# A change to a kernel

A Trainium2 kernel in raw Bass. Each change is traced through the code before it is run; then its result is given, and at the end why.

## The inputs

From the reference program:

~~~python
D_MODEL = 1024
BATCH = 1
SEQ = 2048
DEPTH = 2
DEC_BATCH = 1
DEC_SEQ = 64
PAST_LEN = 1024
CHUNK = 64
N_MIXERS = 2
E_A = D_MODEL
CONV_W = 31
CONV_STATE = CONV_W - 1
E_B = 2 * D_MODEL
H_B = 8
DH_B = E_B // H_B
SGU_CHUNK = 128
EPS = 1e-6
N_A = (DEPTH + 1) // 2
N_B = DEPTH // 2
kernel_name = "chunk_causal_conformer_gmlp_hybrid_step"
_drawn_inputs = setup_inputs
def setup_inputs(seed: int = 0) -> dict:
    key = jax.random.key(seed)
    ks = jax.random.split(key, 20)
    f32 = jnp.float32
    n = jax.random.normal
    return {
        "x_prompt": n(ks[0], (BATCH, SEQ, D_MODEL), f32),
        "x_sample": n(ks[1], (DEC_BATCH, DEC_SEQ, D_MODEL), f32),
        "state_conv": n(ks[2], (N_A, DEC_BATCH, CONV_STATE, E_A), f32) * 0.5,
        "pre_norm_g": 1.0 + 0.02 * n(ks[3], (DEPTH, D_MODEL), f32),
        "post_norm_g": 1.0 + 0.02 * n(ks[4], (DEPTH, D_MODEL), f32),
        "a_w_in": n(ks[5], (N_A, D_MODEL, 3 * E_A), f32) * D_MODEL ** -0.5,
        "a_conv_w": n(ks[6], (N_A, CONV_W, E_A), f32) * CONV_W ** -0.5,
        "a_conv_b": 0.02 * n(ks[7], (N_A, E_A), f32),
        "a_ln_g": 1.0 + 0.02 * n(ks[8], (N_A, E_A), f32),
        "a_ln_b": 0.02 * n(ks[9], (N_A, E_A), f32),
        "a_w_out": n(ks[10], (N_A, E_A, D_MODEL), f32) * E_A ** -0.5,
        "b_w_in": n(ks[11], (N_B, D_MODEL, 3 * E_B), f32) * D_MODEL ** -0.5,
        "b_ln_g": 1.0 + 0.02 * n(ks[12], (N_B, E_B), f32),
        "b_ln_b": 0.02 * n(ks[13], (N_B, E_B), f32),
        "b_w_s": n(ks[14], (N_B, H_B, SGU_CHUNK, SGU_CHUNK), f32) * SGU_CHUNK ** -0.5,
        "b_s_bias": 1.0 + 0.02 * n(ks[15], (N_B, H_B, SGU_CHUNK), f32),
        "b_w_out": n(ks[16], (N_B, E_B, D_MODEL), f32) * E_B ** -0.5,
    }
def setup_inputs(seed=0):
    import zlib
    import numpy as np
    out = dict(_drawn_inputs(seed))
    spreads = {}
    factors = {'post_norm_g': 2.692,
     'a_ln_g': 2.868,
     'a_ln_b': 3.126,
     'b_ln_g': 2.904,
     'b_ln_b': 2.776,
     'b_s_bias': 6.014}
    for name, (base, spread) in spreads.items():
        noise = np.random.default_rng([zlib.crc32(name.encode()), seed]).standard_normal(out[name].shape)
        drawn = base * np.exp(spread * noise) if base else spread * noise
        out[name] = __import__('jax').numpy.asarray(drawn.astype(out[name].dtype))
    for name, factor in factors.items():
        out[name] = (out[name] * factor).astype(out[name].dtype)
    return out
~~~

## The kernel

This version passes the check below. Parts that the changes do not touch are left out, as marked.

~~~python
from contextlib import ExitStack
import concourse.bass as bass
from concourse import mybir
P = 128
D = 1024
EA = 1024
EB = 2048
N_PROMPT, N_SAMPLE = 2048, 64
NT = N_PROMPT + N_SAMPLE
TAPS = 31
EVEN, ODD = 16, 15
HIST = TAPS - 1
# ... lines 13 to 32 left out
VW = 512
NQ = EB // VW
TH = tuple(w // 2 for w in WIDTH)
NG = (1, 2)
GW = tuple(t // n for t, n in zip(TH, NG))
SUBS = tuple(KB * n for n in NG)
KH = KD // 2
LEFT = {"M1": "A11", "M2": "A12", "M3": "S4", "M4": "A22", "M5": "S1", "M6": "S2", "M7": "S3"}
RIGHT = {"M1": "B11", "M2": "B21", "M3": "B22", "M4": "T4", "M5": "T1", "M6": "T2", "M7": "T3"}
SLOTS = (("T3", "B11", "T2", "T1", "B21"), ("T3", "B11", "T2", "B21", "T1"))
SPLITS = (slice(0, 2), slice(2, 5), "B22", "T4")
SUMS = ("T3", "T2", "T1", "T4")
K_ORDER = (tuple(range(KB)), (5, 0, 1, 2, 3, 4, 6, 7) + tuple(range(8, KB)))
EARLY = 14
# ... lines 47 to 53 left out
def conv_plan():
    room = [(("A", n), 6 if n < 6 else 12 if n < BY_VECTOR else 13 if n < 44 else 9) for n in range(4, 2 * UNITS_A - 2)]
    room += [(("O", i), 3) for i in range(8)]
    room += [(("V", q, i), 3 if q == 0 else 5) for q in range(NQ - 1) for i in range(8)]
    room += [(("U", j, part), 3 if part == 1 else 4) for j in range(1, KB - 1) for part in range(3)]
# ... lines 59 to 70 left out
def build(nc, x, x_t, wa_in, wa_out, wb_v, wb_uz, wb_out, hist, conv_w, chan_par, pre_g, post_g, b_gb, ws_t, s_bias,
# ... lines 72 to 83 left out
    with ctx:
# ... lines 85 to 118 left out
        vbs = g("vbs", [P, len(TILES[1]), NQ, 6])
# ... lines 120 to 152 left out
        for i, (at, end) in enumerate(((r1_at, r2_at), (r2_at, c_at))):
# ... lines 154 to 173 left out
        Wh, Wl, raw = [], [], []
        for i in range(3):
# ... lines 176 to 178 left out
            raw.append(Region(at, top)(f"raw{i}", [P, KD, P]))
# ... lines 180 to 222 left out
        QW = at(w_at, "QW", [P, len(SLOTS[0]), 2, KH * P], f32r)
        QWr = at(w_at, "QWr", [P, len(SLOTS[0]), 2, KH * P])
        B12r, B22r, T4r, QBh, QBl = at(w_at + 20480, "B12r", [P, KH * P]), [], [], [], []
        for h, (b22, t4, b22_raw, t4_raw) in enumerate(((r1_at + 49152, r1_at + 53248, r1_at + 59392, m_at + 17920),
                                                        (r1_at + 46080, r1_at + 58880, r1_at + 30464, c_at + 17408))):
            QBh.append({n: at(o, f"{n}h{h}", [P, KH * P], f32r) for n, o in (("B22", b22), ("T4", t4))})
            QBl.append({n: at(o + 2048, f"{n}l{h}", [P, KH * P], f32r) for n, o in (("B22", b22), ("T4", t4))})
            B22r.append([at(w_at + 22528, f"B22r{h}0", [P, KH * P]), at(b22_raw, f"B22r{h}1", [P, KH * P])])
            T4r.append(at(t4_raw, f"T4r{h}", [P, KH * P]))
# ... lines 232 to 236 left out
        for h, sums in enumerate(((("S1", r1_at, r1_at + 8192), ("S2", r1_at + 32768, r1_at + 40960),
                                   ("S3", r1_at + 16384, r1_at + 24576)),
                                  (("S1", r1_at + 8704, r1_at), ("S2", c_at, r1_at + 32768),
                                   ("S3", r1_at + 17408, r1_at + 50176)))):
            hi, lo = {}, {}
            for i in range(2):
                for k in range(2):
                    part = (slice(None), slice(k * KH, (k + 1) * KH), slice(i * TH[h], (i + 1) * TH[h]))
                    hi[f"A{i + 1}{k + 1}"], lo[f"A{i + 1}{k + 1}"] = HBh[h][part], HBl[h][part]
            for n, hi_at, lo_at in sums:
                hi[n] = at(hi_at, f"{n}h{h}", [P, KH, TH[h]], f32r)[:, :, :]
                lo[n] = at(lo_at, f"{n}l{h}", [P, KH, TH[h]], f32r)[:, :, :]
            hi["S4"], lo["S4"] = hi["A21"], lo["A21"]
            QAh.append(hi)
            QAl.append(lo)
        all_k = slice(0, KH)
        SR = [{"S1": [(all_k, at(r1_at + 8192, "S1r0", [P, KH, TH[0]])[:, :, :])],
               "S2": [(all_k, at(r1_at + 40960, "S2r0", [P, KH, TH[0]])[:, :, :])],
               "S3": [(all_k, at(e_at, "S3r0", [P, KH, TH[0]])[:, :, :])],
               "S4": [(all_k, at(r2_at + KD * WIDTH[0] * 4, "S4r0", [P, KD, WIDTH[0]])[:, 0:KH, TH[0]:])]},
              {"S1": [(all_k, at(r1_at, "S1r1", [P, KH, TH[1]])[:, :, :])],
               "S2": [(all_k, at(r1_at + 32768, "S2r1", [P, KH, TH[1]])[:, :, :])],
               "S3": [(slice(0, 3), at(r1_at + 41472, "S3ra", [P, 3, TH[1]])[:, :, :]),
                      (slice(3, 4), at(m_at + 10240, "S3rb", [P, 1, TH[1]])[:, :, :])],
               "S4": [(all_k, at(c_at + 8704, "S4r1", [P, KH, TH[1]])[:, :, :])]}]
# ... lines 262 to 267 left out
        s7h = [at(hi, f"s7h{i}", [P, KB, P], f32r) for i, (hi, lo) in enumerate(s7_at)]
        s7l = [at(lo, f"s7l{i}", [P, KB, P], f32r) for i, (hi, lo) in enumerate(s7_at)]
        st7 = [at(lo, f"st7{i}", [P, KB, P]) for i, (hi, lo) in enumerate(s7_at)]
        x7 = [at(o, f"x7{i}", [P, D]) for i, o in enumerate((w_at + 16384, w_at + 20480))]
# ... lines 272 to 311 left out
        u_hi, u_lo, u_mm, u_gel, u_silu, u_mu, u_mz = (sem(f"u_{n}") for n in
            ("hi", "lo", "mm", "gel", "silu", "mu", "mz"))
        u_ws, u_mask, u_rsmm, u_rsb, u_sbb = (sem(f"u_{n}") for n in ("ws", "mask", "rsmm", "rsb", "sbb"))
        u_ldv, u_gb, u_sub, u_vn, u_vom, u_vo, u_add, u_mix, u_mev, u_sst, u_vst = (sem(f"u_{n}") for n in
            ("ldv", "gb", "sub", "vn", "vom", "vo", "add", "mix", "mev", "sst", "vst"))
        q_raw, q_sum, q_copy, q_add, q_s, q_shi, q_slo = (sem(f"q_{n}") for n in
            ("raw", "sum", "copy", "add", "s", "shi", "slo"))
# ... lines 319 to 323 left out
        b_ldp, b_sh, b_sl, b_left = (sem(f"b_{n}") for n in ("ldp", "sh", "sl", "left"))
# ... lines 325 to 344 left out
            a_pos[n, c] = len(a_free)
            a_free.append((kind, count[kind]))
        def a_end(n):
            return a_pos[n, NCH[n // UNITS_A] - 1] + 1
        def a_turned(n):
            return BY_VECTOR + 2 * (n - BY_VECTOR + 1)
        a_done = {"sig": a_sig, "prod": a_prod, "zs": a_zs}
        A_BANKS = 6
        def a_count(n, c):
            return a_free[a_pos[n, c]][1]
        def c_stored(b):
            return 16 * min(b + 1, JA) + 32 * max(b + 1 - JA, 0)
        def wo_arrived(h, k):
            return w_raw[k], 16 * (4 * h + 1)
        def v_arrived(h, q, k):
            return w_raw[KD * (q % 2) + k], 16 * (4 * h + q // 2 + 2 if q % 2 == 0 else 3 * h + q // 2 + 1)
        def wb_arrived(h, k):
            return w_raw[k], 16 * (4 * h + 4 if k < KD else 3 * h + 3)
        MIX = 6
        def quad_order(h):
            last = SUBS[h] - 1
# ... lines 366 to 377 stand in the diff
        q_order = [quad_order(h) for h in range(2)]
        q_pos = [{p: i + 1 for i, p in enumerate(p for p in order if p[0][0] == "M")} for order in q_order]
        def q_last(h, j):
            return NG[h] * (j + 1) - 1
        def q_mm(h, m, sub):
            return len(q_pos[0]) * h + q_pos[h][m, sub]
        def q_split(h, b, j):
            i = SPLITS.index(b) if b in SPLITS else 0 if SLOTS[h].index(b) < 2 else 1
            return len(SPLITS) * (KB * h + j) + i + 1
        def q_summed(h, b, j):
            return len(SUMS) * (KB * h + j) + SUMS.index(b) + 1
        def q_arrived(h, b, j):
            return (u_raw + [q_raw])[("B11", "B21", "B12", "B22").index(b)], 16 * (KB * h + j + 1)
        def q_copied(h, step, sub):
            return 3 * (SUBS[0] * h + sub) + 1 + (("ab", "m7", "bc") if sub else ("ab", "bc", "m7")).index(step)
        def q_added(h, c, sub):
            return 2 * (SUBS[0] * h + sub) + 1 + ("C22", "C21").index(c)
        def q_gel(h, c, sub):
            n = SUBS[h]
            pair = (("C21", -1), ("C11", 0)) if h == 0 else (("C11", 0), ("C21", -1))
            order = [("C11", 0)] + [(c, i + d) for i in range(1, n) for c, d in pair] + [("C21", n - 1)]
            return 2 * SUBS[0] * h + 1 + order.index((c, sub))
        def q_silu(h, c, sub):
            return 2 * (SUBS[0] * h + sub) + 1 + ("C22", "C12").index(c)
        def q_gated(h, part, j):
            return 2 * (KB * h + j) + part + 1
        def q_cols(h, part, sub):
            c0 = TH[h] * part + GW[h] * (sub % NG[h])
            return slice(c0, c0 + GW[h])
        ADDED = [[("S1a", 0), ("S1b", 0), ("S1c", 0), ("S2a", 0), ("S2b", 0)]
# ... lines 408 to 418 stand in the diff
            return NQ * len(TILES[0]) * h + len(TILES[h]) * q + i
        def v_bank(h, q, i):
            return v_banks[h][(len(TILES[h]) * q + i) % 8]
        def v_last(h, b):
            last = max(i for i in range(NQ * len(TILES[h])) if v_banks[h][i % 8] == b)
            return v_index(h, 0, 0) + last + 1
        V_TILES = tuple(NQ * len(TILES[h]) for h in range(2))
        V_DONE = (V_TILES[0], V_TILES[0] + V_TILES[1])
        def v_stored(h):
            return [16 * sum(1 for u in range(V_DONE[h]) if u % 5 == s) for s in range(5)]
        def half_of(t):
            return 0 if t < 8 else 1
        def n1_whole(t):
            if t >= TURNED:
                return xc[t % 2][:, :, 0:rows(t)]
            return banks(4 if t % 2 else 6).rearrange("p (k n) -> p k n", k=KD)[:, :, 0:rows(t)]
        def in_half(h_tile, t):
            o = t * P - ORG[half_of(t)]
            return h_tile[:, :, o:o + rows(t)]
        def rows_of(dram, t):
            return dram[t * P:t * P + rows(t), :]
# ... lines 440 to 451 left out
        def b_split(t, part=1):
            i = t - TILES[half_of(t)][0]
            if half_of(t) == 0 and part == 0 and i < 2:
                return 2 - i
            return 10 * half_of(t) + (i + 3 if i >= 2 else 2 * part + i + 1)
# ... lines 457 to 466 left out
        def low_half(t):
            return slice(rows(t), 2 * rows(t))
# ... lines 469 to 474 left out
        def _(sp):
# ... lines 476 to 487 left out
            def a_load(n):
                if n >= 3:
                    sp.wait_ge(a_mm, a_end(n - 3))
                sp.dma_start(kp(raw[n % 3]), wa_in[n % UNITS_A, :, :]).then_inc(a_raw[n % 3], 16)
# ... lines 492 to 559 left out
            def v_load(h, q):
                s = NQ * h + q
# ... lines 562 to 569 left out
            def q_load(h, b, j):
                if j > 0:
                    if b == "B12":
                        sp.wait_ge(q_sum, q_summed(h, "T3", j - 1))
                    if b == "B11":
                        sp.wait_ge(u_mm, q_mm(h, "M1", q_last(h, j - 1)))
                    if b == "B21":
                        sp.wait_ge(u_mm, q_mm(h, "M2", q_last(h, j - 1)))
# ... lines 578 to 582 left out
                sp.dma_start(q_raw_of(h, b, j), wb_uz[2 * j + m, :, k * KH * P:(k + 1) * KH * P])\
# ... lines 584 to 586 left out
            def v_stage(h):
# ... lines 588 to 598 left out
                for q in range(NQ):
                    if 2 <= q + 1 < NQ:
# ... lines 601 to 604 left out
            def vt_load(h, j):
                c0, first = slice(j * P, (j + 1) * P), TILES[h][0]
                if j == 0:
                    sp.wait_ge(v_bn, V_DONE[h])
                    for s, v in enumerate(v_stored(h)):
# ... lines 610 to 620 left out
            def wb_load(h, i):
                k, last = K_ORDER[h][i], SUBS[h] - 1
                if h == 0 and k == 0:
                    sp.wait_ge(u_mm, q_mm(h, "M5", last))
                if h == 0 and k == 6:
                    sp.wait_ge(u_mm, q_mm(h, "M4", last))
# ... lines 627 to 629 left out
                if h == 1 and k == 5:
                    sp.wait_ge(u_mm, q_mm(h, "M7", last))
                if h == 1 and k == 0:
                    sp.wait_ge(u_mm, q_mm(h, "M5", last))
                if h == 1 and k == 6:
                    sp.wait_ge(u_mm, q_mm(h, "M4", last))
                    sp.wait_ge(u_mu, q_gated(h, 1, KB - 1))
                sp.dma_start(b_raw(h, i), wb_out[k * P:(k + 1) * P, :]).then_inc(w_raw[k], 16)
            def s_load(t, part=1):
                h, i = half_of(t), t - TILES[half_of(t)][0]
                ks, done = slice(0, KB), s7_landed(t)[0]
                if in_parts(t) and part == 0:
                    ks = slice(0, EARLY)
# ... lines 643 to 645 left out
                    else:
                        sp.wait_ge(u_mm, q_mm(h, "M6" if i else "M7", SUBS[h] - 1))
                if in_parts(t) and part == 1:
                    ks, done = slice(EARLY, KB), b_ldp
# ... lines 650 to 656 left out
                sp.dma_start(st7[s7_slot(t)][:, ks, 0:rows(t)], s_d[t, :, ks, 0:rows(t)]).then_inc(done, 16)
# ... lines 658 to 661 left out
            def q_stage(h):
                vt_load(h, 0)
                if h == 0:
                    sp.wait_ge(q_slo, s_split(h, "S3"))
                    sbb_load(h)
                for j in range(KB):
# ... lines 668 to 671 left out
                    if h == 0:
                        for part in range(3):
                            c_loads(("U", j, part))
# ... lines 675 to 767 left out
        def _(pool):
# ... lines 769 to 776 left out
            def a_low(n):
                pool.wait_ge(a_hi, n + 1)
                pool.wait_ge(a_lo, n)
                nc.gpsimd.tensor_tensor(kp(Wl[n % 3]), kp(raw[n % 3]), kp(Wh[n % 3]).bitcast(fp32), ALU.subtract)\
# ... lines 781 to 784 left out
            def n1_rsqrt(t):
                pool.wait_ge(n1_sq, t + 1)
                s = slice(t, t + 1)
# ... lines 788 to 828 left out
            def v_stage(h):
                first, n = TILES[h][0], len(TILES[h])
                for q in range(NQ):
# ... lines 832 to 839 left out
                s = slice(first, first + n)
# ... lines 841 to 848 left out
            def q_add_ahead(h, b, j):
                if b == "T3":
# ... lines 851 to 853 left out
                    pool.wait_ge(u_mm, q_mm(h, "M7", q_last(h, j - 1)))
                    one_in, two_in, op = "B22", "B12", ALU.subtract
                else:
                    pool.wait_ge(*q_arrived(h, "B11", j))
                    pool.wait_ge(q_sum, q_summed(h, "T3", j))
                    pool.wait_ge(u_mm, q_mm(h, "M6", q_last(h, j - 1)))
                    one_in, two_in, op = "T3", "B11", ALU.add
                nc.gpsimd.tensor_tensor(q_raw_of(h, b, j), q_raw_of(h, one_in, j), q_raw_of(h, two_in, j), op)\
                    .then_inc(q_sum, 1)
            def u_stage(h):
                for j in range(KB):
                    if h == 0 and 0 < j < KB - 1:
                        q_add_ahead(h, "T3", j + 1)
                        q_add_ahead(h, "T2", j + 1)
                    if j >= 1:
                        s_store(h, j - 1)
                    if h == 1:
                        pool.wait_ge(u_vo, j + 1)
                        nc.gpsimd.dma_start(v_out[:, j * P:(j + 1) * P], vo[:, :]).then_inc(u_vst, 16)
                        if j + 1 < KB:
                            q_add_ahead(h, "T3", j + 1)
                            q_add_ahead(h, "T2", j + 1)
                    if h == 0:
                        for part in range(3):
                            y_stores(("U", j, part))
                s_store(h, KB - 1)
            def b_end_rsqrt(t):
                n, s = rows(t), slice(t % 2, t % 2 + 1)
# ... lines 882 to 892 left out
            def b_stage(h):
                for i, t in enumerate(TILES[h]):
# ... lines 895 to 942 left out
        def _(act):
# ... lines 944 to 957 left out
            def a_high(n):
                act.wait_ge(a_raw[n % 3], 16 * (n // 3 + 1))
                nc.scalar.activation(kp(Wh[n % 3]), kp(raw[n % 3]), ACT.Copy).then_inc(a_hi, 1)
# ... lines 961 to 1042 left out
            def v_high(h, q, k):
                s = NQ * h + q
                act.wait_ge(*v_arrived(h, q, k))
                nc.scalar.activation(Vh[s % 2][:, k, :], rawv[s % 2][:, k, :], ACT.Copy).then_inc(v_hi, 1)
            def v_stage(h):
                first, n = TILES[h][0], len(TILES[h])
                last = first + n - 1
                o_square(last)
                for k in range(3, 5):
                    v_high(h, 0, k)
                n2_square(last)
                n2_high(last - 1)
                for k in range(5, 7):
                    v_high(h, 0, k)
                n2_high(last)
                v_high(h, 0, 7)
                for q in range(NQ):
                    for i in range(n):
                        if q + 1 < NQ and i < KD:
                            v_high(h, q + 1, i)
                        if q + 1 == NQ and i == 2:
                            q_high(h, SPLITS[0], 0)
# ... lines 1065 to 1072 stand in the diff
                            act.wait_ge(u_sst, 16 * KB)
                        if u >= 5:
                            act.wait_ge(v_bn, u - 4)
                            act.wait_ge(v_st[u % 5], 16 * (u // 5))
                        if first + i == TAIL:
                            nc.scalar.activation(vb[u % 5][0:m, :], PS[low_half(TAIL), v_bank(h, q, i), :], ACT.Copy)\
                                .then_inc(t_copy, 1)
                            act.wait_ge(t_sum, q + 2)
                        nc.scalar.activation(vb[u % 5][0:m, :], PS[0:m, v_bank(h, q, i), :], ACT.Gelu).then_inc(v_gel, 1)
            def v_norm(j):
                act.wait_ge(u_ldv, 16 * (j + 1))
                act.wait_ge(v_neg, 1)
                for i in range(8):
                    b = vt[:, i, :]
                    last = nc.scalar.activation(b, b, ACT.Identity, scale=vrs[:, i:i + 1], bias=vneg[:, i:i + 1])
                last.then_inc(u_vn, 1)
            def q_high(h, b, j):
                if b == SPLITS[0]:
                    act.wait_ge(q_sum, q_summed(h, "T3", j))
                    act.wait_ge(*q_arrived(h, "B11", j))
                elif b == SPLITS[1]:
                    act.wait_ge(q_sum, q_summed(h, "T1", j))
                    act.wait_ge(*q_arrived(h, "B21", j))
                elif b == "B22":
                    act.wait_ge(*q_arrived(h, b, j))
                else:
                    act.wait_ge(q_sum, q_summed(h, b, j))
                if b in SPLITS[0:2]:
                    out, raw = QW[:, b, 0, :], QWr[:, b, 1, :]
                else:
                    out, raw = QBh[h][b][:, :], q_raw_of(h, b, j)
                    if j > 0:
                        act.wait_ge(u_mm, q_mm(h, {"B22": "M3", "T4": "M4"}[b], q_last(h, j - 1)))
                    else:
                        act.wait_ge(v_mm, V_DONE[h])
                        if h == 1:
# ... lines 1109 to 1119 stand in the diff
                if sub < 2:
                    act.wait_ge(v_gel, v_last(h, 1 + sub))
                else:
                    act.wait_ge(q_add, q_added(h, "C21", sub - 2))
                nc.scalar.activation(PS[:, 1 + sub % 2, 0:GW[h]], PS[:, 0, 0:GW[h]], ACT.Copy).then_inc(q_copy, 1)
            def copy_bc(h, sub):
                act.wait_ge(u_mm, q_mm(h, "M6", sub))
                if sub == 0:
                    act.wait_ge(v_gel, v_last(h, 3))
                else:
                    act.wait_ge(u_silu, q_silu(h, "C12", sub - 1))
                nc.scalar.activation(PS[:, 3, 0:GW[h]], PS[:, 1 + sub % 2, 0:GW[h]], ACT.Copy).then_inc(q_copy, 1)
            def copy_m7(h, sub):
                act.wait_ge(u_mm, q_mm(h, "M7", sub))
                if sub >= 2:
                    act.wait_ge(q_add, q_added(h, "C21", sub - 2))
                nc.scalar.activation(m7[h][sub % 2][:, :], PS[:, 4, 0:GW[h]], ACT.Copy).then_inc(q_copy, 1)
            def gelu_11(h, sub):
                j = sub // NG[h]
                act.wait_ge(u_mm, q_mm(h, "M2", sub))
                if j > 0:
# ... lines 1141 to 1147 left out
                nc.scalar.activation(c, c, ACT.Gelu).then_inc(u_gel, 1)
            def silu_22(h, sub):
                act.wait_ge(q_add, q_added(h, "C22", sub))
                c = sz[:, q_cols(h, 1, sub)]
                nc.scalar.activation(c, c, ACT.Silu).then_inc(u_silu, 1)
            def silu_12(h, sub):
                j = sub // NG[h]
                act.wait_ge(u_mm, q_mm(h, "M3", sub))
                if j > 0:
                    act.wait_ge(u_mz, KB * h + j)
                if sub == 0:
                    act.wait_ge(v_bn, V_DONE[h])
                    for s, v in enumerate(v_stored(h)):
                        act.wait_ge(v_st[s], v)
                nc.scalar.activation(sz[:, q_cols(h, 0, sub)], PS[:, 3, 0:GW[h]], ACT.Silu).then_inc(u_silu, 1)
            def q_stage(h):
                last = SUBS[h] - 1
                if h == 1:
                    copy_ab(h, 0)
                s_high(h, "S3", slice(0, 1))
                if h == 0:
# ... lines 1169 to 1175 stand in the diff
                    q_high(h, "T4", 0)
                    v_norm(0)
                    gelu_11(h, 0)
                    copy_m7(h, 0)
                    q_high(h, SPLITS[0], 1)
                    s_high(h, "S4")
                else:
                    s_high(h, "S4")
                    copy_m7(h, 0)
                    gelu_11(h, 0)
                    q_high(h, "B22", 0)
                    q_high(h, "T4", 0)
                for sub in range(1, last + 1):
                    j, first = sub // NG[h], sub % NG[h] == 0
                    silu_22(h, sub - 1)
                    if first:
                        q_high(h, SPLITS[1], j)
                    copy_ab(h, sub)
                    copy_m7(h, sub)
                    if h == 0:
                        v_norm(j)
# ... lines 1197 to 1209 left out
                            b_high(h, 0)
                        t_high(TILES[h][0], 0)
                    gelu_11(h, sub)
                    if h == 1:
                        gelu_21(h, sub - 1)
                for i in range(h, 4):
                    b_high(h, i)
                if h == 1:
                    t_high(TILES[h][1], 0)
                silu_22(h, last)
                silu_12(h, last)
                gelu_21(h, last)
            def b_high(h, i):
                k = K_ORDER[h][i]
                act.wait_ge(*wb_arrived(h, k))
                if i == AHEAD[0]:
                    act.wait_ge(u_mm, q_mm(h, "M4", SUBS[h] - 1))
                nc.scalar.activation(Wbh[k // 8][:, k % 8, :], b_raw(h, i), ACT.Copy).then_inc(b_hi, 1)
            def t_high(t, part=1):
                h, i = half_of(t), t - TILES[half_of(t)][0]
                ks = slice(0, KB)
                if in_parts(t) and part == 0:
                    ks = slice(0, EARLY)
                    if i == 0:
                        act.wait_ge(u_mm, q_mm(h, ("M5", "M2")[h], SUBS[h] - 1))
                if in_parts(t) and part == 1:
                    ks = slice(EARLY, KB)
                    act.wait_ge(b_ldp, 32 * (h + 1))
                else:
                    act.wait_ge(*s7_landed(t))
                if i >= 3:
                    act.wait_ge(o_main, s7_before(t))
                n, s = rows(t), s7_slot(t)
                nc.scalar.activation(s7h[s][:, ks, 0:n], st7[s][:, ks, 0:n], ACT.Copy).then_inc(b_sh, 1)
            def b_square(t):
                act.wait_ge(o_main, bi(t) + 1)
                if t > TILES[half_of(t)][0]:
                    act.wait_ge(o_sq, bi(t))
                if t > TILES[half_of(t)][0] + 1:
                    act.wait_ge(o_r2, bi(t) - 1)
                n, s, b = rows(t), t % 2, b_pair(t)
                square_mean(t7b[0:n, :], banks(b)[0:n, :], ss7[0:n, s:s + 1], o_sq)
            def b_end_squares(t):
                n, s, b = rows(t), t % 2, b_pair(t)
                act.wait_ge(o_main, bi(t) + 1)
                act.wait_ge(o_sq, bi(t))
                act.wait_ge(o_r2, bi(t) - 1)
                nc.scalar.activation(t7b[0:n, 0:512], PS[low_half(t), b, :], ACT.Copy).then_inc(t_copy, 1)
                act.wait_ge(t_sum, NQ + 2)
# ... lines 1259 to 1261 left out
                act.wait_ge(t_sum, NQ + 3)
# ... lines 1263 to 1320 left out
        def _(dve):
# ... lines 1322 to 1346 left out
            def a_low(n):
# ... lines 1348 to 1350 left out
                split_low(kp(Wl[n % 3]), kp(raw[n % 3]), kp(Wh[n % 3]), a_lo)
# ... lines 1352 to 1433 left out
            def o_mean(t):
                n, s = rows(t), slice(t % 2, t % 2 + 1)
# ... lines 1436 to 1508 left out
            def v_low(h, q, k):
                s = NQ * h + q
                dve.wait_ge(v_hi, KD * s + k + 1)
                split_low(Vl[s % 2][:, k, :], rawv[s % 2][:, k, :], Vh[s % 2][:, k, :], v_lo)
            def v_stage(h):
# ... lines 1514 to 1530 left out
                for q in range(NQ):
                    for i in range(n):
                        if q + 1 < NQ and i < KD:
                            v_low(h, q + 1, i)
                        if q + 1 == NQ:
# ... lines 1536 to 1549 left out
                for i, t in enumerate(TILES[h]):
                    m = rows(t)
                    nc.vector.bn_aggr(vmv[0:m, t, :], vbs[0:m, i, :, :]).then_inc(v_agg, 1)
            def v_norm(j):
                parts = ((P, slice(0, 8), slice(8, 16), 8), (N_SAMPLE, slice(8, 9), slice(16, 17), 1))
# ... lines 1555 to 1558 left out
                for n, ts, of, k in parts:
# ... lines 1560 to 1562 left out
                for n, ts, of, k in parts:
# ... lines 1564 to 1573 left out
            def u_sums(h):
                dve.wait_ge(u_rsmm, h + 1)
                if h == 0:
                    dve.wait_ge(q_slo, s_split(h, "S3"))
# ... lines 1578 to 1600 left out
            def q_add_up(h, b, j):
                if b == "T3":
                    dve.wait_ge(*q_arrived(h, "B22", j))
                    dve.wait_ge(*q_arrived(h, "B12", j))
                    if j > 0:
                        dve.wait_ge(u_mm, q_mm(h, "M7", q_last(h, j - 1)))
                    one_in, two_in, op = "B22", "B12", ALU.subtract
                if b == "T2":
                    dve.wait_ge(*q_arrived(h, "B11", j))
                    dve.wait_ge(q_sum, q_summed(h, "T3", j))
                    if j > 0:
                        dve.wait_ge(u_mm, q_mm(h, "M6", q_last(h, j - 1)))
                    one_in, two_in, op = "T3", "B11", ALU.add
                if b == "T1":
                    dve.wait_ge(q_sum, q_summed(h, "T2", j))
                    if j > 0:
                        dve.wait_ge(u_mm, q_mm(h, "M5", q_last(h, j - 1)))
                    one_in, two_in, op = "B22", "T2", ALU.subtract
                if b == "T4":
                    dve.wait_ge(*q_arrived(h, "B21", j))
                    if j > 0:
                        dve.wait_ge(u_lo, q_split(h, "T4", j - 1))
                    one_in, two_in, op = "B21", "T2", ALU.subtract
                nc.vector.tensor_tensor(q_raw_of(h, b, j), q_raw_of(h, one_in, j), q_raw_of(h, two_in, j), op)\
                    .then_inc(q_sum, 1)
            def q_low(h, b, j):
                dve.wait_ge(q_sum, q_summed(h, "T2" if b == SPLITS[0] else "T4", j))
                dve.wait_ge(u_hi, q_split(h, b, j))
                if b in SPLITS[0:2]:
                    out, raw, hi = QW[:, b, 1, :], QWr[:, b, 1, :], QW[:, b, 0, :]
                else:
                    out, raw, hi = QBl[h][b][:, :], q_raw_of(h, b, j), QBh[h][b][:, :]
                split_low(out, raw, hi, u_lo)
            def s_add(h, step):
                n = step[0:2]
                first = {"S1a": ("A21h", "A22h", ALU.add), "S2a": ("S1", "A11h", ALU.subtract),
                         "S3a": ("A11h", "A21h", ALU.subtract), "S4a": ("A12h", "S2h", ALU.subtract)}
                more = {"S1b": ("A21l", ALU.add), "S1c": ("A22l", ALU.add), "S2b": ("A11l", ALU.subtract),
                        "S3b": ("A11l", ALU.add), "S3c": ("A21l", ALU.subtract), "S4b": ("A12l", ALU.add),
                        "S4c": ("S2l", ALU.subtract)}
                def part(name, ks):
                    if name == "S1":
                        return SR[h]["S1"][0][1]
                    return (QAh if name[-1] == "h" else QAl)[h][name[0:-1]][:, ks, :].bitcast(fp32)
                for i, (ks, raw) in enumerate(SR[h][n]):
                    if step == "S1a":
                        dve.wait_ge(v_mm, v_index(h, NQ - 1, 0))
                    if step == "S2a":
                        dve.wait_ge(q_s, s_added(h, "S1c"))
                    if step == "S4a":
                        dve.wait_ge(q_shi, s_split(h, "S2"))
                        if h == 0:
                            dve.wait_ge(v_mm, V_DONE[h])
                            dve.wait_ge(q_s, s_added(h, "S3c"))
                    if step == "S4c":
                        dve.wait_ge(q_slo, s_split(h, "S2"))
                    if step in first:
                        one_in, two_in, op = first[step]
                        one, two = part(one_in, ks), part(two_in, ks)
                    else:
                        two_in, op = more[step]
# ... lines 1662 to 1669 stand in the diff
                if i == 0:
                    q_add_up(h, "T3", 0)
                    s_add(h, "S1a")
                if h == 1 and i == 0:
                    s_add(h, "S1b")
                if i == 1:
                    q_add_up(h, "T2", 0)
                    q_add_up(h, "T1", 0)
                    s_add(h, "S1c" if h else "S1b")
                if h == 1 and i == 1:
                    s_add(h, "S2a")
                if i == 2:
                    q_add_up(h, "T4", 0)
                    s_add(h, "S2b" if h else "S1c")
                if h == 1 and i == 2:
                    s_add(h, "S3a")
                if i == 3:
                    q_low(h, SPLITS[0], 0)
                    q_low(h, SPLITS[1], 0)
                if h == 0:
                    if i == 3:
                        s_add(h, "S2a")
                    if i == 4:
                        s_add(h, "S2b")
                    if i == 5:
                        s_add(h, "S3a")
                        s_low(h, "S2")
                    if i == 6:
                        s_add(h, "S3b")
                        s_low(h, "S1")
                    if i == 7:
                        s_add(h, "S3c")
                else:
                    if i == 4:
                        s_low(h, "S2")
                        s_add(h, "S3b")
                    if i == 5:
                        s_add(h, "S3c")
                        s_add(h, "S4a")
# ... lines 1709 to 1714 stand in the diff
                dve.wait_ge(q_copy, q_copied(h, "m7", sub))
                if j > 0:
                    dve.wait_ge(u_mz, KB * h + j)
                if h == 1 and sub == 0:
                    dve.wait_ge(q_slo, s_split(h, "S3"))
                nc.vector.tensor_tensor(sz[:, q_cols(h, 1, sub)], PS[:, 3, 0:GW[h]], m7[h][sub % 2][:, :], ALU.add)\
                    .then_inc(q_add, 1)
            def add_21(h, sub):
                j = sub // NG[h]
                dve.wait_ge(u_mm, q_mm(h, "M4", sub))
                if j > 0:
                    dve.wait_ge(u_mu, q_gated(h, 1, j - 1))
                nc.vector.tensor_tensor(gu[h][:, q_cols(h, 1, sub)], PS[:, 1 + sub % 2, 0:GW[h]], m7[h][sub % 2][:, :],
                                        ALU.add).then_inc(q_add, 1)
            def q_gate_u(h, part, j):
                c = slice(part * TH[h], (part + 1) * TH[h])
                dve.wait_ge(u_gel, q_gel(h, ("C11", "C21")[part], q_last(h, j)))
                dve.wait_ge(u_mev, KB * h + j + 1)
                nc.vector.tensor_tensor(m6[:, c], m6[:, c], gu[h][:, c], ALU.mult).then_inc(u_mu, 1)
            def q_gate_z(h, j):
                dve.wait_ge(u_silu, q_silu(h, "C12", q_last(h, j)))
                dve.wait_ge(u_mu, q_gated(h, 1, j))
                c = slice(0, WIDTH[h])
                nc.vector.tensor_tensor(m6[:, c], m6[:, c], sz[:, c], ALU.mult).then_inc(u_mz, 1)
            def q_stage(h):
                first, last = TILES[h][0], SUBS[h] - 1
# ... lines 1741 to 1761 stand in the diff
                    q_low(h, "T4", 0)
                for j in range(KB):
                    if j > 0:
                        p = q_last(h, j - 1)
                        if h == 1:
                            u_mixed(h, j - 1)
                        add_22(h, p)
                        q_add_up(h, "T1", j)
                        q_add_up(h, "T4", j)
                        if h == 0:
                            u_mixed(h, j - 1)
                        q_low(h, SPLITS[1], j)
                        q_gate_u(h, 0, j - 1)
                    fill(("U", j, 0) if h == 0 else None)
                    fill(("U", j, 1) if h == 0 else None)
                    if j > 0:
                        add_21(h, p)
                        q_low(h, "B22", j)
                        q_low(h, "T4", j)
                    if h == 0:
# ... lines 1782 to 1817 left out
            def t_low(t, part=1):
                dve.wait_ge(b_sh, b_split(t, part))
                i, n = s7_slot(t), rows(t)
                ks = slice(0, KB)
                if in_parts(t):
                    ks = (slice(0, EARLY), slice(EARLY, KB))[part]
                low = s7h[i][:, ks, low_half(t)] if t == TAIL else s7l[i][:, ks, 0:n]
                split_low(low, st7[i][:, ks, 0:n], s7h[i][:, ks, 0:n], b_sl)
            def b_gain(t):
# ... lines 1827 to 1829 left out
                if t == TAIL:
                    for c in range(2):
                        tail_sum(PS[0:n, b_pair(t) + c, :], t7b[0:n, 512 * c:512 * (c + 1)], NQ + 2 + c)
# ... lines 1833 to 1889 left out
        def _(pe):
# ... lines 1891 to 1916 left out
            def a_first_chunk():
                for half in range(2):
                    pe.wait_ge(n1_lo, 2 * (half + 1))
                    cols = slice(256 * half, 256 * (half + 1))
# ... lines 1921 to 1968 left out
            def o_spread(t):
# ... lines 1970 to 1973 left out
                for i, column in enumerate((rs3, rm3)):
# ... lines 1975 to 2062 left out
            def v_product(h, q, i, k):
                t = TILES[h][i]
                s, n = (NQ * h + q) % 2, rows(t)
# ... lines 2066 to 2070 left out
            def v_stage(h):
                first, n = TILES[h][0], len(TILES[h])
                last = first + n - 1
                for k in range(KD):
                    pe.wait_ge(v_lo, KD * NQ * h + k + 1)
# ... lines 2076 to 2085 left out
                for q in range(NQ):
                    for i in range(4 if q == 0 else 0, n):
                        if i == 0:
                            pe.wait_ge(v_lo, KD * (NQ * h + q + 1))
# ... lines 2090 to 2118 left out
            def q_product(h, m, sub):
                a, b, j = LEFT[m], RIGHT[m], sub // NG[h]
                bank = {"M1": 0, "M2": 0, "M6": 1 + sub % 2, "M5": 3, "M3": 3, "M7": 4, "M4": 1 + sub % 2}[m]
# ... lines 2122 to 2124 left out
                if m == "M1":
# ... lines 2126 to 2129 left out
                if m == "M7":
# ... lines 2131 to 2134 left out
                if m in ("M6", "M2"):
                    pe.wait_ge(q_copy, q_copied(h, "ab", sub))
                if m == "M5":
                    pe.wait_ge(q_copy, q_copied(h, "bc", sub))
                if m == "M3":
                    pe.wait_ge(q_add, q_added(h, "C22", sub))
                if m == "M4":
                    pe.wait_ge(q_copy, q_copied(h, "bc", sub))
                cols = slice(GW[h] * (sub % NG[h]), GW[h] * (sub % NG[h] + 1))
                for k in range(KH):
                    w = slice(k * P, (k + 1) * P)
# ... lines 2146 to 2149 left out
                    last = three(PS[:, bank, 0:GW[h]], wh, wl, QAh[h][a][:, k, cols], QAl[h][a][:, k, cols],
                                 k == 0 and m in ("M1", "M7"), k == KH - 1, seeded=True)
                last.then_inc(u_mm, 1)
            def q_stage(h):
                for m, i in q_order[h]:
                    if m == "mix":
# ... lines 2156 to 2169 left out
            def b_first_tiles(h):
                first, last_sub = TILES[h][0], SUBS[h] - 1
                order = [(t, i) for t in (first, first + 1) for i in range(4)]
                order += [(t, i) for i in range(4, KB) for t in (first, first + 1)]
                for t, i in order:
# ... lines 2175 to 2191 left out
            def b_stage(h):
                first, n = TILES[h][0], len(TILES[h])
                b_first_tiles(h)
                for i in range(2, n):
                    t = first + i
                    pe.wait_ge(b_sl, b_split(t))
                    if i == 2:
                        pe.wait_ge(u_silu, q_silu(h, "C12", SUBS[h] - 1))
                        pe.wait_ge(q_add, q_added(h, "C21", SUBS[h] - 1))
# ... lines 2201 to 2267 left out
def kernel(x_prompt, x_sample, state_conv, pre_norm_g, post_norm_g, a_w_in, a_conv_w, a_conv_b, a_ln_g, a_ln_b,
# ... lines 2269 to 2285 left out
    ins = {
# ... lines 2287 to 2290 left out
        "wb_v": wb[:, EB:2 * EB].reshape(KD, P, NQ, VW).transpose(2, 0, 1, 3),
# ... lines 2292 to 2320 left out
~~~

## The check

Each version is built for the chip and then run in the instruction-level simulator with its race detector on. The run must end, and the outputs must be finite and agree with the reference within bounds. A version can fail by a data race, a semaphore race, a deadlock, NaN or inf, wrong values, a read of memory that it has not written, or a refusal by the build. The simulator fills memory that was never written with NaN and refuses most reads of bytes that still belong to an earlier tile. The race detector takes semaphore waits and drains, with what follows from them, as order. Queue order serves between TensorE's matmuls and transposes, except in the row-tile case below; on another engine it does not order a compute instruction's write after an earlier compute instruction's read, whatever the distance. It also counts as data races, when nothing orders them, two engines on one PSUM bank and 32-partition quadrant, reads included; two matmuls from different row tiles of one tiling mode into one bank and quadrant; and two Pool instructions in which different Q7 cores both read or both write the same 16 partitions, the cores being counted from each operand's start partition. A wait on an engine's compute instruction covers its earlier compute instructions. Most reads of SBUF or PSUM bytes last written under another tensor's name are refused, padding included.

## Change 1, to the kernel above

~~~diff
--- before.py
+++ after.py
@@ -366,12 +366,13 @@
             order = [("M1", 0), ("rs", 0)] + [(m, 0) for m in ("M6", "M2", "M7", "M5")]
             order += [("mix", 0)] * (NG[h] == 1)
             for sub in range(1, last + 1):
-                order += [("M1", sub), ("M7", sub), ("M3", sub - 1), ("M4", sub - 1), ("M6", sub)]
+                middle = [("M4", sub - 1), ("M6", sub)]
+                order += [("M1", sub), ("M7", sub), ("M3", sub - 1)] + (middle[::-1] if sub == last and h == 1 else middle)
                 mix = [("mix", sub // NG[h])] * (sub % NG[h] == NG[h] - 1)
                 if sub == last and h == 0:
                     order += mix + [("M5", sub), ("M2", sub)]
                 elif sub == last:
-                    order += [("M2", sub), ("M5", sub)] + mix
+                    order += [("M5", sub), ("M2", sub)] + mix
                 else:
                     order += [("M2", sub)] + mix + [("M5", sub)]
             return order + [("M3", last), ("M4", last)]
@@ -408,11 +409,16 @@
                  + [(f"S3{c}", i) for c in "abc" for i in range(len(SR[h]["S3"]))]
                  + [(f"S4{c}", 0) for c in "abc"] for h in range(2)]
         SPLIT = [[("S2", 0), ("S1", 0), ("S3", 0), ("S4", 0)],
-                 [("S2", 0), ("S3", 0), ("S3", 1), ("S1", 0), ("S4", 0)]]
+                 [("S2", 0), ("S1", 0), ("S3", 0), ("S3", 1), ("S1", 1), ("S4", 0)]]
+        HALVED = (slice(0, KH - 1), slice(KH - 1, KH))
+        def s_parts(h, n):
+            if (h, n) == (1, "S1"):
+                return [(ks, SR[h][n][0][1][:, ks, :]) for ks in HALVED]
+            return SR[h][n]
         def s_added(h, step, part=0):
             return len(ADDED[0]) * h + ADDED[h].index((step, part)) + 1
         def s_split(h, n, part=None):
-            part = len(SR[h][n]) - 1 if part is None else part
+            part = len(s_parts(h, n)) - 1 if part is None else part
             return len(SPLIT[0]) * h + SPLIT[h].index((n, part)) + 1
         v_banks = ((6, 7, 0, 1, 2, 3, 4, 5), (6, 3, 2, 7, 0, 1, 4, 5))
         def v_index(h, q, i):
@@ -1065,8 +1071,8 @@
                             q_high(h, SPLITS[1], 0)
                         if q + 1 == NQ and i == (5, 3)[h]:
                             s_high(h, "S2")
-                        if h == 0 and q + 1 == NQ and i == 6:
-                            s_high(h, "S1")
+                        if q + 1 == NQ and i == (6, 5)[h]:
+                            s_high(h, "S1", slice(0, 1))
                         u, m = v_index(h, q, i), rows(first + i)
                         act.wait_ge(v_mm, u + 1)
                         if h == 1 and u == V_DONE[0]:
@@ -1109,11 +1115,11 @@
                             act.wait_ge(q_slo, s_split(h, "S3"))
                 nc.scalar.activation(out, raw, ACT.Copy).then_inc(u_hi, 1)
             def s_high(h, n, parts=None):
-                if (h, n) not in ((0, "S2"), (1, "S2"), (0, "S1")):
+                if n != "S2" and (n, parts) != ("S1", slice(0, 1)):
                     act.wait_ge(v_mm, V_DONE[h])
                 step = {"S1": "S2b", "S2": "S2b", "S3": "S3c", "S4": "S4c"}[n]
                 act.wait_ge(q_s, s_added(h, step, len(SR[h][n]) - 1))
-                for ks, raw in SR[h][n][parts or slice(None)]:
+                for ks, raw in s_parts(h, n)[parts or slice(None)]:
                     nc.scalar.activation(QAh[h][n][:, ks, :], raw, ACT.Copy).then_inc(q_shi, 1)
             def copy_ab(h, sub):
                 act.wait_ge(u_mm, q_mm(h, "M1", sub))
@@ -1169,7 +1175,7 @@
                     copy_ab(h, 0)
                 if h == 1:
                     s_high(h, "S3", slice(1, 2))
-                    s_high(h, "S1")
+                    s_high(h, "S1", slice(1, 2))
                 copy_bc(h, 0)
                 if h == 0:
                     q_high(h, "B22", 0)
@@ -1662,8 +1668,8 @@
                         dve.wait_ge(q_s, s_added(h, f"{n}{chr(ord(step[2]) - 1)}", i))
                         one, two = raw, part(two_in, ks)
                     nc.vector.tensor_tensor(raw, one, two, op).then_inc(q_s, 1)
-            def s_low(h, n):
-                for i, (ks, raw) in enumerate(SR[h][n]):
+            def s_low(h, n, parts=None):
+                for i, (ks, raw) in list(enumerate(s_parts(h, n)))[parts or slice(None)]:
                     dve.wait_ge(q_shi, s_split(h, n, i))
                     split_low(QAl[h][n][:, ks, :], raw, QAh[h][n][:, ks, :], q_slo)
             def q_ahead(h, i):
@@ -1709,6 +1715,8 @@
                     if i == 6:
                         s_add(h, "S4b")
                         s_add(h, "S4c")
+                    if i == 7:
+                        s_low(h, "S1", slice(0, 1))
             def add_22(h, sub):
                 j = sub // NG[h]
                 dve.wait_ge(u_mm, q_mm(h, "M5", sub))
@@ -1741,21 +1749,20 @@
                 s_low(h, "S3")
                 if h == 0:
                     s_add(h, "S4a")
+                    s_add(h, "S4b")
                     dve.wait_ge(v_rs, 1)
                     nc.vector.scalar_tensor_tensor(out=vneg[:, :], in0=vmv[:, 0:8, 0], scalar=-1.0, in1=vrs[:, 0:8],
                                                    op0=ALU.mult, op1=ALU.mult).then_inc(v_neg, 1)
                 if h == 1:
-                    s_low(h, "S1")
-                if h == 0:
-                    s_add(h, "S4b")
+                    s_low(h, "S1", slice(1, 2))
                 u_sums(h)
                 if h == 0:
+                    q_add_up(h, "T3", 1)
+                    q_add_up(h, "T2", 1)
+                    s_add(h, "S4c")
                     q_low(h, "B22", 0)
                     q_low(h, "T4", 0)
-                    q_add_up(h, "T3", 1)
-                    q_add_up(h, "T2", 1)
                     q_low(h, SPLITS[0], 1)
-                    s_add(h, "S4c")
                 s_low(h, "S4")
                 if h == 1:
                     q_low(h, "B22", 0)
~~~

### Trace

1. Hunks in order.
 - `quad_order`: in half 1, last sub only, M6(last) goes before M4(last-1) and M5(last) before M2(last). Semaphore `u_mm`, PSUM banks 0 to 3.
 - `SPLIT[1]`, `HALVED`, `s_parts`, `s_split`: S1 of half 1 becomes two pieces, k 0:3 and 3:4. Semaphores `q_shi`, `q_slo`.
 - ACT `v_stage`: `s_high(h, "S1", slice(0, 1))` at i = 6 (h=0) or 5 (h=1).
 - `s_high`: S1's first piece no longer waits for `V_DONE`.
 - ACT `q_stage`: half 1 does only piece 1 there.
 - `s_low` takes parts; `q_ahead` gets i == 7 for h=1.
 - DVE `q_stage`: S4b moves ahead of `v_neg`; T3(1), T2(1) and S4c move ahead of the B22 and T4 lows.

2. `q_shi` counts. ACT in half 0 issues S2, S1, S3, S4, and `s_parts(0,"S1")` has length 1, so values are 1 to 4. In half 1 it issues S2 (i=3), S1 piece 0 (i=5), S3 piece 0, S3 piece 1, S1 piece 1, S4: values 5, 6, 7, 8, 9, 10. `SPLIT[1]` lists that same order, with base `len(SPLIT[0])` = 4. They agree.

3. `q_slo` counts. DVE in half 1: S2 at i=4, S1 piece 0 at i=7, `s_low(h, "S3")` (two pieces), S1 `slice(1, 2)`, S4: 5 to 10 again. `list(enumerate(...))[parts]` keeps the index, so piece 1 waits `s_split(1,"S1",1)` = 9. A bare `s_split(h,"S1")` means the last piece, also 9, so a consumer of all S1 waits for both pieces.

4. Does the early S1 high overwrite V weights still in use? With WIDTH[1] = 1088, TH = 544, each k is 2176 bytes. S1 raw and low are r1+0..8704. High begins at r1+8704; piece 0 ends at 8704+6528 = 15232, piece 1 covers 15232..17408. Half 0 already writes S1 high at r1+0..8192 and raw at 8192..16384 without `V_DONE`, ordered through S1a's `dve.wait_ge(v_mm, v_index(h, NQ - 1, 0))`. The V buffers go by `s % 2` with s = 4h+q, the same parity in both halves. Piece 0 stays below 16384, and its wait on S2b follows S1a on DVE. Piece 1 crosses 16384, and `s_high` gives it the `V_DONE` wait, as `(n, parts)` is ("S1", slice(1,2)). The V region's own declaration is left out; half 0's use supports the bound.

5. Is S1 low in place safe? `S1l1` and `S1r1` share r1+0..8704. Piece 0 writes k 0:3 only, so piece 1's later read of k=3 still finds `S1r1` bytes. S2a read raw S1 on DVE earlier, and DVE queue order does not cover a write after it. `s_low` waits `q_shi` >= 6, ACT sent that after waiting `q_s` for S2b, and S2b's increment covers S2a. ACT's own read of the raw is covered by the same wait.

6. Can i == 7 stall? DVE there waits for ACT's high at i=5, which needs S2b from DVE i=2. ACT at i=5 waits older products and `v_bn` u-4. No cycle.

7. Last trip of the order for half 1: SUBS = 32, last = 31. New: M1(31), M7(31), M3(30), M6(31), M4(30), M5(31), M2(31), mix, M3(31), M4(31). Trips 1 to 30 are unchanged. All `q_mm` values are computed from the list.

8. Banks. M6(31) uses bank 2 after `copy_ab`(31), which waits `q_added(h,"C21",29)`, the last reader of bank 2. M4(30) uses bank 1 after `copy_bc`(30). `copy_bc`(31) reads bank 2 and writes bank 3, while PE is in bank 1. M5(31) enters bank 3 after that copy. M2(31) is in bank 0 after `copy_ab`(31), while DVE reads bank 3 in `add_22`(31). The Trainium skill's PSUM page calls for separation by bank and quadrant, and each pair has it.

9. Does a deadlock arise? M6(31) needs `copy_ab`(31), behind `silu_22`(30), which needs `add_22`(30), which needs M5(30); none needs M4(30). M5(31) now blocks M2(31) and needs `copy_bc`(31). On ACT `t_high(TILES[h][0], 0)` waits M2(31) in half 1. If it stood ahead of `copy_bc`(31) there would be a cycle. After that line only `gelu_11` and `gelu_21` remain in the trip, so the copy is in the left-out lines before it. `copy_bc`(31) needs `silu_12`(30), which needs M3(30), already earlier.

10. Who relied on M5(31) implying M2(31)? `wb_load` half 1, k = 0, waits M5(last), then DMA-writes `b_raw`. M2 reads A12 and B21; in half 1 B21 is QW slot 3, w+12288..16384. Is `b_raw` there? Its declaration is left out. The wait pattern helps: half 0 runs M5 before M2 with the same wait for k = 0, and k = 5 in half 1 waits only M7, S3's reader. If its row blocks of 4096 bytes began at r1, r1+20480 would lie inside S3 high, and k 0 to 3 would match S1. `t_high` waits ("M5","M2")[h], exactly the last reader of slot 3 in each half, so the s7 buffers plausibly own the slots. That wait still names M2. Unseen `s_load` waits remain a residual risk.

11. Who relied on M6(31) implying M4(30)? A wait on M6(last) protecting T4 or A22 would already have failed, as M4(31) reads both later. Closed.

12. DVE start of half 0. `q_s` keeps S4a, S4b, S4c. `q_sum` gives T3(1)=5, T2(1)=6, after T4(0)=4. `u_lo` order is unchanged. T3(1) waits M7(0), T2(1) waits M6(0) and B11(1), whose load waits M1(0). M1, M6, M2 and M7 use S2, S3, T3, T2, B11 and B21 splits made before; B22 and T4 lows serve M3 and M4, later in the order. ACT's `v_norm(0)` needs `v_neg`, still ahead of the adds. B22(0) raw is in another buffer than B22(1), and T4 raw is its own, so the delayed lows still read intact data. S4b moved up depends on S4a alone; S4c's S2 low is long done.

13. Weighing: no certain fault. The riskiest new access is ACT's early S1 high at r1+8704..15232, closed by S1a's `v_mm` wait via `q_s` and by the 15232 bound. Second is the M5/M2 swap against DMA reuse, supported by half 0's pattern but partly on left-out lines. The forecast is a pass.

Verdict before the run: it passes the check (chance of passing: 82 in 100).

### Result

The version passed the check. It also gave the right result on a Trainium2 chip.

## Why change 1 passed

A near version failed with a data race:

~~~text
RaceCondition: Single-core race (core 0)
WRITE(s7h0_222) without proper synchronization with prior op READ(QW_177) which is PE instruction #10731, but this WRITE is only synchronized with PE instructions through #10729.
Prior Instruction I-21800 :  PE Matmult out=[dt.float32@PS_set:[[4096, 128], [1, 272]]] in=[dt.float32r@HBl1_81_set+4624:[[8704, 128], [1, 272]], dt.float32r@QW_177_set+3072:[[5120, 128], [1, 128]]] start_tensor_calc=False stop_tensor_calc=False tile_size=(128, 128) tile_position=(0, 0) 
[cut]
~~~

From that version to this one:

~~~diff
--- before.py
+++ after.py
@@ -1238,5 +1238,5 @@
                     ks = slice(0, EARLY)
                     if i == 0:
-                        act.wait_ge(u_mm, q_mm(h, "M5", SUBS[h] - 1))
+                        act.wait_ge(u_mm, q_mm(h, ("M5", "M2")[h], SUBS[h] - 1))
                 if in_parts(t) and part == 1:
                     ks = slice(EARLY, KB)
~~~

The easiest place to break was half 1's new tail, `[("M5", sub), ("M2", sub)] + mix`. A wait on an engine's compute instruction covers its earlier compute instructions, as the check states, and not its later ones. A wait on M5(31) therefore no longer covers M2(31).

M2 multiplies A12 by B21. In half 1 `SLOTS[1]` puts B21 in slot 3 of `QW`, which starts at element 3 × 1024 = 3072. The message's read is `QW_177_set+3072`. Its other operand, `HBl1_81_set+4624`, is 4 × 1088 + 272, so k = 4 and the second column group. That is A12 for an odd sub, here M2(31).

The near version waited on `"M5"` in `t_high`, the ACT writer of `s7h0`. The message says this covered PE only through #10729, while the read was #10731. #10729 is likely M5(31)'s last matmul, and #10731 M2(31)'s second.

This version waits on `("M5", "M2")[h]`. In half 0 slot 3 holds T1, read by M5; in half 1 it holds B21, read by M2. Each half thus names the last reader of slot 3. That line already stood in the kernel before change 1, where half 1's M5 followed M2, so there a wait on M5 would have covered M2 too.

The trace in hindsight. Step 10 decided it: it asked who relied on M5(31) implying M2(31), placed B21 in slot 3, and found that `t_high` names the last reader of slot 3 in each half. The near version's message confirms that `s7h0` overlaps that slot, which step 10 only called plausible.

Step 10's placing of `b_raw` was a guess from the wait pattern. Steps 4 and 9 also leaned on left-out lines: the V region's declaration and the position of `copy_bc`(31). The pass settles these for the simulator, as well as the unseen `s_load` waits. Recounted, the semaphore values 5 to 10, the bound 15232 and T3(1) = 5, T2(1) = 6 all hold.

To carry over. When two matmul groups swap places on the TensorE queue, look up every wait that names the group now issued earlier, and check whether the buffer it frees is still read by the group now issued later.
